# A change to a kernel

A Trainium2 kernel in raw Bass. Each change is traced through the code before it is run; then its result is given, and at the end why.

## The inputs

From the reference program:

~~~python
D_MODEL = 1024
BATCH = 1
SEQ = 256
DEPTH = 2
DEC_BATCH = 8
DEC_SEQ = 8
PAST_LEN = 2048
PAGE_SIZE = 128
CHUNK = 128
D_A = D_MODEL // 2
CH_A = 128
G_A = D_A // CH_A
D_B = D_MODEL // 2
EXPAND_B = 128
H_B = D_B // EXPAND_B
DK_B = EXPAND_B
DV_B = D_B // H_B
HGRN_CHUNK = 64
SPLITS = [D_A, D_A, D_B, D_B, D_B, D_B, D_MODEL, D_MODEL]
IN_COLS = sum(SPLITS)
D_FF = ((8 * D_MODEL // 3 + 127) // 128) * 128
N_EXPERTS = 8
TOP_K = 2
N_DENSE = (DEPTH + 1) // 2
N_MOE = DEPTH // 2
EPS = 1e-6
kernel_name = "gmlp_hgrn2_gated_hybrid_step"
_drawn_inputs = setup_inputs
def setup_inputs(seed: int = 0) -> dict:
    key = jax.random.key(seed)
    ks = jax.random.split(key, 24)
    f32 = jnp.float32
    def nrm(k, shape, scale):
        return jax.random.normal(k, shape, f32) * scale
    def gain(k, shape):
        return 1.0 + 0.05 * jax.random.normal(k, shape, f32)
    return {
        "x_prompt": nrm(ks[0], (BATCH, SEQ, D_MODEL), 1.0),
        "x_sample": nrm(ks[1], (DEC_BATCH, DEC_SEQ, D_MODEL), 1.0),
        "state_hgrn": nrm(ks[2], (DEPTH, DEC_BATCH, H_B, DK_B, DV_B), 0.5),
        "norm_mix_g": gain(ks[3], (DEPTH, D_MODEL)),
        "w_in": nrm(ks[4], (DEPTH, D_MODEL, IN_COLS), D_MODEL ** -0.5),
        "ln_v_g": gain(ks[5], (DEPTH, D_A)),
        "ln_v_b": nrm(ks[6], (DEPTH, D_A), 0.02),
        "w_spatial": nrm(ks[7], (DEPTH, G_A, CHUNK, CHUNK), CHUNK ** -0.5),
        "b_spatial": gain(ks[8], (DEPTH, G_A, CHUNK)),
        "lower_bounds": nrm(ks[9], (DEPTH, D_B), 0.5),
        "hgrn_norm_g": gain(ks[10], (DEPTH, D_B)),
        "w_branch_a": nrm(ks[11], (DEPTH, D_A, D_MODEL), D_A ** -0.5),
        "w_branch_b": nrm(ks[12], (DEPTH, D_B, D_MODEL), D_B ** -0.5),
        "w_out": nrm(ks[13], (DEPTH, D_MODEL, D_MODEL), D_MODEL ** -0.5),
        "norm_ffn_g": gain(ks[14], (DEPTH, D_MODEL)),
        "dense_w_gate": nrm(ks[15], (N_DENSE, D_MODEL, D_FF), D_MODEL ** -0.5),
        "dense_w_up": nrm(ks[16], (N_DENSE, D_MODEL, D_FF), D_MODEL ** -0.5),
        "dense_w_down": nrm(ks[17], (N_DENSE, D_FF, D_MODEL), D_FF ** -0.5),
        "router_w": nrm(ks[18], (N_MOE, D_MODEL, N_EXPERTS), D_MODEL ** -0.5),
        "moe_w_gate": nrm(ks[19], (N_MOE, N_EXPERTS, D_MODEL, D_FF), D_MODEL ** -0.5),
        "moe_w_up": nrm(ks[20], (N_MOE, N_EXPERTS, D_MODEL, D_FF), D_MODEL ** -0.5),
        "moe_w_down": nrm(ks[21], (N_MOE, N_EXPERTS, D_FF, D_MODEL), D_FF ** -0.5),
        "final_norm_g": gain(ks[22], (D_MODEL,)),
    }
def setup_inputs(seed=0):
    import zlib
    import numpy as np
    out = dict(_drawn_inputs(seed))
    spreads = {}
    factors = {}
    for name, (base, spread) in spreads.items():
        noise = np.random.default_rng([zlib.crc32(name.encode()), seed]).standard_normal(out[name].shape)
        drawn = base * np.exp(spread * noise) if base else spread * noise
        out[name] = __import__('jax').numpy.asarray(drawn.astype(out[name].dtype))
    for name, factor in factors.items():
        out[name] = (out[name] * factor).astype(out[name].dtype)
    return out
~~~

## The kernel

This version passes the check below. Parts that the changes do not touch are left out, as marked.

~~~python
import concourse.bass as bass
from concourse import mybir
from contextlib import ExitStack
def hybrid_trunk_program(nc, A, OUT):
    F = mybir.dt.float32
    R = mybir.dt.float32r
    I32 = mybir.dt.int32
    U32 = mybir.dt.uint32
    ALU = mybir.AluOpType
    ACT = mybir.ActivationFunctionType
    D = A["x_prompt"].shape[2]
    TP = A["x_prompt"].shape[1]
    NSEQ, LS = A["x_sample"].shape[0], A["x_sample"].shape[1]
    T = TP + NSEQ * LS
    LAYERS = A["w_in"].shape[0]
    KD = D // 128
    DA = A["ln_v_g"].shape[1]
    H = DA // 128
# ... lines 19 to 21 left out
    TOK = [(0, 128), (128, 128), (256, 64)]
    NT = len(TOK)
    STAT = [(t0, 0) if sz == 128 else (t0 + sz - 128, 128 - sz) for t0, sz in TOK]
    CH = 64
    NPC = TP // CH
    PAIRS = TP // 128
    EPS = 1e-6
    LEVELS = [32, 16, 8, 4, 2, 1]
# ... lines 30 to 33 left out
    PIECE = CHUNK // 2
    RING = 2 * AHEAD
# ... lines 36 to 70 left out
    for L in range(LAYERS):
        for sec, i in MIX:
# ... lines 73 to 113 left out
    def place(name, shape, dt=F, offset=None):
        size = 4
        for s in shape[1:]:
            size *= s
        if offset is None:
            offset = at[0]
            at[0] += -(-size // 32) * 32
        return nc.alloc_sbuf_tensor_at(name, shape, dt, offset=offset)
    raw = place("weights_raw", [128, RING, PIECE])
    whi = place("weights_high", [128, RING, PIECE], R)
    wlo = place("weights_low", [128, RING, PIECE], R)
# ... lines 125 to 128 left out
    xh = place("moving_high", [128, KD, T], R)
    xl_at = at[0]
    xl = place("moving_low", [128, KD, T], R)
    ident = place("identity", [128, 128])
    ones = place("ones", [128, 128])
    upper = place("upper_ones", [128, 128])
    iota = place("iota_row", [128, 128])
# ... lines 136 to 141 stand in the diff
    r8 = place("row_spread", [LS, NSEQ * LS])
    eps_t = place("eps", [128, 1])
    NROW = 2 * LAYERS * KD + 2 * LAYERS * H
    prow = place("param_rows", [NROW, 128])
    prm = place("param_columns", [128, NROW])
# ... lines 147 to 152 left out
    lng = place("ln_gain", [128, DA])
    lnb = place("ln_shift", [128, DA])
# ... lines 155 to 172 left out
    def later(name, shape, dt, offset):
        return place(name, shape, dt, offset)
# ... lines 175 to 180 left out
    V = later("value", [128, NT, DA], F, o); o += 4 * NT * DA
# ... lines 182 to 184 left out
    sc = later("scores", [128, PAIRS, H, 128], F, o)
    scs = later("scores_sample", [64, H, 64], F, o + 4 * PAIRS * H * 128); o += 4 * PAIRS * H * 128 + 4 * H * 64
    z_at = o
    Z = later("level_product", [128, H, T], F, o); o += W5
    e_at = o
    E = later("level_decay", [128, H, T], F, o); o += W5
    Q = later("query", [128, H, T], F, o); o += W5
    k_at = o
    K = later("key", [128, H, T], F, o); o += W5
    g_at = o
    G = later("log_decay", [128, H, T], F, o); o += W5
    kdt = later("key_decayed_tok", [128, NT, DA], F, o)
    o += 4 * NT * DA
    QE = later("query_decayed", [128, H, T], F, o); o += W5
# ... lines 199 to 205 stand in the diff
    blo = later("b_low", [128, H, T], R, g_at)
    xt = later("x_rows", [128, NT, D], F, z_at)
    rh = later("scaled_high", [128, KD, T], R, region)
    rl = later("scaled_low", [128, KD, T], R, region + 2 * W5)
    fh = later("hidden_high", [128, KF, T], R, region)
# ... lines 211 to 254 left out
    bank = [ctx.enter_context(nc.psum_tensor(f"bank{i}", [128, 512], F)) for i in range(8)]
# ... lines 256 to 310 left out
    kdt_ready = sem("key_decayed_tok_ready")
# ... lines 312 to 325 left out
    upd_psum = sem("state_update_psum")
# ... lines 327 to 332 left out
    vex_ready = sem("value_by_sequence_ready")
# ... lines 334 to 427 left out
    def base(L):
# ... lines 429 to 449 left out
    def _(sp):
        sp.dma_start(xt[:, 0:PAIRS, :], A["x_prompt"][0].rearrange("(t p) d -> p t d", p=128)).then_inc(x_in[0], 16)
        sp.dma_start(xt[0:64, PAIRS, :], A["x_sample"].rearrange("b j d -> (b j) d")).then_inc(x_in[1], 16)
# ... lines 453 to 482 left out
    def _(pool):
        links = [0]
        def link(ins):
            links[0] += 1
            ins.then_inc(pool_link, 1)
            pool.wait_ge(pool_link, links[0])
# ... lines 489 to 496 left out
        nc.gpsimd.affine_select(out=ident[:], in_=ident[:], compare_op=ALU.not_equal, fill=1.0, base=0,
                                pattern=[[-1, 128]], channel_multiplier=1).then_inc(first_ready, 1)
        pool.wait_ge(first_ready, 3)
        link(nc.gpsimd.affine_select(out=upper[:], in_=ones[:], compare_op=ALU.is_ge, fill=0.0, base=0,
                                     pattern=[[1, 128]], channel_multiplier=-1))
# ... lines 502 to 510 left out
        link(nc.gpsimd.affine_select(out=lmask[:, 0, :], in_=lmask[:, 0, :], compare_op=ALU.not_equal, fill=1.0, base=0,
                                     pattern=[[-1, 128]], channel_multiplier=1))
        for n, lv in enumerate(LEVELS):
# ... lines 514 to 516 left out
            link(nc.gpsimd.affine_select(out=v, in_=v, compare_op=ALU.is_ge, fill=0.0, base=0,
                                         pattern=[[-2 * lv, nb], [0, 2 * lv]], channel_multiplier=1))
            link(nc.gpsimd.affine_select(out=v, in_=v, compare_op=ALU.is_ge, fill=0.0, base=lv - 1,
                                         pattern=[[2 * lv, nb], [0, 2 * lv]], channel_multiplier=-1))
        link(nc.gpsimd.memset(smask[:], 1.0))
        link(nc.gpsimd.memset(smask[:, 0:TP:CH], 0.0))
        link(nc.gpsimd.memset(smask[:, TP:T:LS], 0.0))
        link(nc.gpsimd.memset(bmask[:], 1.0))
        link(nc.gpsimd.affine_select(out=bmask[:], in_=bmask[:], compare_op=ALU.is_ge, fill=0.0, base=0,
# ... lines 526 to 539 stand in the diff
        for L in range(LAYERS):
            pool.wait_ge(layer_in, 64 * (L + 1))
            pool.wait_ge(vn_ready, NT * (L + 1))
            pool.dma_start(OUT["v_rows"][L].rearrange("b j c -> (b j) c"), vn[0:64, PAIRS, :]).then_inc(vrow_out, 16)
            pool.wait_ge(lev_diff, NLEV * (L + 1))
            load_s0(L, 0)
            pool.wait_ge(lev_prod, NLEV * (L + 1))
            pool.wait_ge(score_psum, score_count(L, 1))
            pool.wait_ge(act_emptied, tile[(L, "value", NT - 1)][3])
# ... lines 549 to 552 left out
            pool.wait_ge(state_ready, NPC * (L + 1))
# ... lines 554 to 574 left out
        pool.dma_start(HN[0:TP, 0:HALF].rearrange("(t p) d -> p t d", p=128), hn[:, 0:PAIRS, 0:HALF]).then_inc(hn_first, 16)
        pool.dma_start(HN[TP:T, 0:HALF], hn[0:64, PAIRS, 0:HALF]).then_inc(hn_first, 16)
# ... lines 577 to 584 left out
        pool.dma_start(SUM[0:TP].rearrange("(t p) d -> p t d", p=128), acc[:, 0:PAIRS, :]).then_inc(y_added, 16)
        pool.dma_start(SUM[TP:T], acc[0:64, PAIRS, :]).then_inc(y_added, 16)
# ... lines 587 to 590 left out
        def scatter_add():
            pool.indirect_dma_start(out=SUM, out_offset=bass.IndirectOffsetOnAxis(ap=idx_s[:, 0:1], axis=0), in_=Y[:],
                                    in_offset=None, compute_op=ALU.add).then_inc(y_added, 16)
# ... lines 594 to 605 left out
        for t, (t0, sz) in enumerate(TOK):
            pool.dma_start(acc[0:sz, t, :], SUM[t0:t0 + sz]).then_inc(acc_in[t], 16)
        extra_blocks(pool, extra)
    @block.scalar
    def _(act):
        links = [0]
        fn = nc.scalar.activation
        def link(ins):
            links[0] += 1
            ins.then_inc(act_link, 1)
            act.wait_ge(act_link, links[0])
        def split_high(c, half):
# ... lines 618 to 622 left out
            fn(whi[:, p % RING, 0:n], raw[:, p % RING, 0:n], ACT.Copy).then_inc(high_done, 1)
# ... lines 624 to 635 left out
        def scaled_high_part(n, j):
            act.wait_ge(scaled_ready, KD * (n - 1) + j + 1)
            fn(scaled_operands(n)[0][:, j, :], xn[:, j, :], ACT.Copy).then_inc(scaled_high, 1)
        def norm(n, parts=True, after_root=None, midway=None):
# ... lines 640 to 645 left out
            if parts:
                for j in range(KD):
                    if midway and j == KD // 2:
                        midway()
                    if n == 2:
                        act.wait_ge(pe_mark, mark_after[2 * base(n // 2) + j // (KD // 2)])
                    act.wait_ge(xn_ready, KD * n + j + 1)
                    fn(xh[:, j, :], xn[:, j, :], ACT.Copy).then_inc(xh_ready, 1)
        def empties(L, sec, j, out, f, psz=128, cols=T, scale=1.0):
            b, mark = tile[(L, sec, j)][0:2]
            act.wait_ge(pe_mark, mark)
            fn(out, bank[b][0:psz, 0:cols], f, scale=scale).then_inc(act_emptied, 1)
        def normed_rows(hf_):
            for t, (_, sz) in enumerate(TOK):
                act.wait_ge(hn_psum, NT * hf_ + t + 1)
                fn(hn[0:sz, t, 512 * hf_:512 * hf_ + 512], bank[4 + t][0:sz, :], ACT.Copy).then_inc(y_ready, 1)
        nc.scalar.preload_act_table(ACT.Sqrt)
        act.wait_ge(first_ready, 3)
        for j in range(KD):
            square(0, j)
            if j % 2:
                fn(h[:, j, :], bank[j % 4][:, 0:T], ACT.Copy).then_inc(h_odd, 1)
# ... lines 668 to 676 left out
        for L in range(LAYERS):
            if L:
                norm(2 * L)
            for i, (sec, part) in enumerate(MIX):
# ... lines 681 to 688 left out
                if i == B_AT:
                    for hd in range(H):
                        act.wait_ge(b_ready, H * L + hd + 1)
                        fn(bhi[:, hd], Q[:, hd], ACT.Copy).then_inc(b_high, 1)
                if sec == "forget":
                    for j in (2 * part, 2 * part + 1):
                        empties(L, sec, j, G[:, j, :], ACT.Copy)
                elif sec == "q":
# ... lines 697 to 704 stand in the diff
                        act.wait_ge(s0_out[1], 16 * L)
                    for j, (_, sz) in enumerate(TOK):
                        empties(L, sec, j, vn[0:sz, j, :], ACT.Gelu, sz, DA)
                elif sec == "u":
                    for j in (2 * part, 2 * part + 1):
                        empties(L, sec, j, u[:, j, :], ACT.Gelu)
                elif sec == "gate_a":
                    for j in (2 * part, 2 * part + 1):
                        empties(L, sec, j, xn[:, j, :], ACT.Tanh, scale=0.5)
                elif sec == "out_gate":
                    if part == 0:
                        act.wait_ge(a_ready, H * (L + 1))
                    for j in (2 * part, 2 * part + 1):
                        empties(L, sec, j, u[:, j, :], ACT.Silu)
# ... lines 719 to 721 left out
                if i == DECAYS_AT:
# ... lines 723 to 726 left out
                    fn(Z[:], Z[:], ACT.Exp).then_inc(gap_exp, 1)
# ... lines 728 to 747 left out
                if i == GATES_AT:
# ... lines 749 to 756 left out
                    link(fn(Z[:], G[:], ACT.Abs))
                    link(fn(Z[:], Z[:], ACT.Exp, scale=-1.0))
                    fn(E[:], Z[:], ACT.Ln, bias=1.0).then_inc(softplus_a, 1)
                if i == KEYS_AT:
# ... lines 761 to 763 left out
                    else:
                        act.wait_ge(lb_ready, 2)
                        for j in range(H):
                            ins = fn(K[:, j], E[:, j], ACT.Exp, bias=lbt[:, 2, j:j + 1])
                        ins.then_inc(key_ready, 1)
                        act.wait_ge(bound_arg, L)
                        link(fn(QE[:], Z[:], ACT.Abs))
# ... lines 771 to 779 stand in the diff
                    act.wait_ge(lev_diff, NLEV * L + li + 1)
                    fn(E[:, :, 0:n], E[:, :, 0:n], ACT.Exp).then_inc(lev_exp, 1)
                if MIX_AT <= i < MIX_AT + H:
                    g = i - MIX_AT
                    act.wait_ge(a_ready, H * L + g + 1)
                    fn(ahi[:, g], u[:, g], ACT.Copy).then_inc(a_high, 1)
                if i == OUT_AT:
                    for hd in range(H):
                        act.wait_ge(o_psum, H * L + hd + 1)
                        fn(Q[:, hd, :], bank[4 + hd][:, 0:T], ACT.Copy).then_inc(o_ready, 1)
# ... lines 790 to 793 left out
                if sec == "branch_b":
                    for j in range(4 * part, 4 * part + 4):
                        act.wait_ge(merged_ready, KD * L + j + 1)
                        fn(xh[:, j, :], xn[:, j, :], ACT.Copy, scale=0.5).then_inc(merged_high, 1)
            if L % 2 == 0:
# ... lines 799 to 803 left out
                for i, (sec, part) in enumerate(FFN):
# ... lines 805 to 823 left out
                    if sec == "up":
                        for j in (0, 1):
                            act.wait_ge(dve_emptied, tile[(L, "up", 2 * part + j)][3])
                            fn(fh[:, 2 * part + j, :], hf[:, j, :], ACT.Copy).then_inc(hid_high, 1)
        normed_rows(1)
        act.wait_ge(y_ready, NO)
        act.dma_start(HN[0:TP, 512:D].rearrange("(t p) d -> p t d", p=128), hn[:, 0:PAIRS, 512:D]).then_inc(hn_out, 16)
        act.dma_start(HN[TP:T, 512:D], hn[0:64, PAIRS, 512:D]).then_inc(hn_out, 16)
# ... lines 832 to 835 left out
        for n, (t, hf_) in enumerate(OUTS):
            act.wait_ge(sum_psum, n + 1)
            fn(acc[0:TOK[t][1], t, 512 * hf_:512 * hf_ + 512], bank[ROW_BANK[n % 3]][0:TOK[t][1], :], ACT.Copy).then_inc(
# ... lines 839 to 842 left out
        def expert_in_high(item):
            for hh in range(2):
                act.wait_ge(xg_psum, 2 * item + hh + 1)
                fn(xeh[:, 4 * hh:4 * hh + 4, :], bank[hh][:], ACT.Copy).then_inc(xg_high, 1)
        def hidden_high(item, j):
            ts = group_tiles(j)
            act.wait_ge(het_psum, NG * item + j + 1)
            fn(heh[:, ts[0]:ts[-1] + 1, :], bank[4 + j % 2][:, 0:128 * len(ts)], ACT.Copy).then_inc(heh_ready, 1)
        def high_of(item, i, half):
# ... lines 852 to 855 left out
            fn(whi[:, p % RING, 0:n], raw[:, p % RING, 0:n], ACT.Copy).then_inc(high_done, 1)
        def chunk(item, i, last, ahead):
# ... lines 858 to 878 left out
            if kind == "down" and j == PICK_AT and not ahead:
# ... lines 880 to 883 left out
                fn(pick_t[:], bank[0][:, 0:T], ACT.Copy).then_inc(pickt_ready, 1)
            if i == NEC - 1 and not ahead:
                act.wait_ge(kept, item + 1)
                for hh in range(2):
# ... lines 888 to 891 left out
                    fn(yh[:, 512 * hh:512 * hh + 512], bank[DOWN_BANK + hh][:], ACT.Copy, scale=gate_s[:, 0:1]).then_inc(
                        y_ready, 1)
            if i == NEC - 1 and ahead:
                act.wait_ge(pe_mark, 2 * NEC * item + (MB + 2 * NEC))
                act.wait_ge(kept, item + 1)
                for hh in range(2):
                    fn(Y[:, 512 * hh:512 * hh + 512], bank[DOWN_BANK + hh][:], ACT.Copy, scale=gate_s[:, 0:1]).then_inc(
# ... lines 899 to 922 left out
    def _(dve):
        links = [0]
        v = nc.vector
        def link(ins):
            links[0] += 1
            ins.then_inc(dve_link, 1)
            dve.wait_ge(dve_link, links[0])
        def split_low(c, half):
# ... lines 931 to 933 left out
            v.tensor_tensor(wlo[:, p % RING, 0:n], raw[:, p % RING, 0:n],
                            whi[:, p % RING, 0:n].bitcast(F), ALU.subtract).then_inc(low_done, 1)
        def add_square(n, j):
# ... lines 937 to 941 left out
            else:
                dve.wait_ge(summed, KD * n + j)
                v.tensor_tensor(ssum[:], ssum[:], sq[:, j % 2, :], ALU.add).then_inc(summed, 1)
        def scale_residual(n, j):
            col = (P_FFN if n % 2 else P_MIX) + KD * (n // 2) + j
            v.tensor_scalar(xn[:, j, :], h[:, j, :], prm[:, col:col + 1], None, ALU.mult).then_inc(scaled_ready, 1)
        def scaled_low_part(n, j):
            high, low = scaled_operands(n)
            dve.wait_ge(scaled_high, KD * (n - 1) + j + 1)
            v.tensor_tensor(low[:, j, :], xn[:, j, :], high[:, j, :].bitcast(F), ALU.subtract).then_inc(scaled_low, 1)
        def first_outputs_divided(out, L, sec):
            for j in (0, 1):
                dve.wait_ge(act_emptied, tile[(L, sec, j)][3])
                v.tensor_tensor(out[:, j, :], out[:, j, :], bank[4][:, 0:T], ALU.mult).then_inc(scaled_out, 1)
        def norm(n, parts=True, after_inverse=None, midway=None):
# ... lines 957 to 962 left out
            for j in range(KD + 1):
                if midway and j == KD // 2:
                    midway()
                if j < KD:
                    v.scalar_tensor_tensor(out=xn[:, j, :], in0=h[:, j, :], scalar=prm[:, col + j:col + j + 1],
                                           in1=bank[4][:, 0:T], op0=ALU.mult, op1=ALU.mult).then_inc(xn_ready, 1)
# ... lines 969 to 972 left out
        def waits_tile(L, sec, j):
            b, mark, _, _, _ = tile[(L, sec, j)]
            dve.wait_ge(pe_mark, mark)
            return bank[b]
        def add_residual(L, sec, j):
            b = waits_tile(L, sec, j)
            v.tensor_tensor(h[:, j, :], h[:, j, :], b[:, 0:T], ALU.add).then_inc(dve_emptied, 1)
# ... lines 980 to 999 left out
        link(v.scalar_tensor_tensor(out=lbt[:, 1], in0=lbt[:, 0], scalar=0.0, in1=lbt[:, 4], op0=ALU.min,
                                    op1=ALU.subtract))
        v.tensor_tensor(lbt[:, 2], lbt[:, 1], lbt[:, 0], ALU.subtract).then_inc(lb_ready, 1)
        for L in range(LAYERS):
# ... lines 1004 to 1008 left out
            def merged_low_part(j, L=L):
                dve.wait_ge(merged_high, KD * L + j + 1)
                v.scalar_tensor_tensor(out=xl[:, j, :], in0=xn[:, j, :], scalar=0.5, in1=xh[:, j, :].bitcast(F),
                                       op0=ALU.mult, op1=ALU.subtract).then_inc(merged_low, 1)
            for i, (sec, part) in enumerate(MIX):
                c = base(L) + i
                split_low(c + AHEAD, 0)
                if sec == "branch_a":
                    for j in range(4 * part, 4 * part + 4):
                        b = waits_tile(L, sec, j)
                        dve.wait_ge(act_emptied, tile[(L, "gate_a", j)][3])
                        v.scalar_tensor_tensor(out=xn[:, j, :], in0=xn[:, j, :], scalar=1.0, in1=b[:, 0:T], op0=ALU.add,
                                               op1=ALU.mult).then_inc(dve_emptied, 1)
                if sec == "branch_b":
                    for j in range(4 * part, 4 * part + 4):
                        b = waits_tile(L, sec, j)
                        dve.wait_ge(act_emptied, tile[(L, "gate_b", j)][3])
                        v.scalar_tensor_tensor(out=tmp[:, j % 2, :], in0=gb[:, j, :], scalar=1.0, in1=b[:, 0:T], op0=ALU.add,
                                               op1=ALU.mult).then_inc(dve_emptied, 1)
                        dve.wait_ge(dve_emptied, tile[(L, sec, j)][3])
                        v.tensor_tensor(xn[:, j, :], xn[:, j, :], tmp[:, j % 2, :], ALU.add).then_inc(merged_ready, 1)
# ... lines 1030 to 1033 left out
                if sec == "w_out":
                    for j in (2 * part, 2 * part + 1):
# ... lines 1036 to 1039 left out
                        else:
                            v.tensor_scalar(xn[:, j, :], h[:, j, :], prm[:, P_FFN + KD * L + j:P_FFN + KD * L + j + 1],
                                            None, ALU.mult).then_inc(xn_ready, 1)
# ... lines 1043 to 1047 left out
                if i == KEYS_AT:
                    dve.wait_ge(softplus_a, L + 1)
                    link(v.scalar_tensor_tensor(out=Z[:], in0=G[:], scalar=0.0, in1=E[:], op0=ALU.min, op1=ALU.subtract))
                    v.tensor_tensor(E[:], Z[:], G[:], ALU.subtract).then_inc(logsig_ready, 1)
# ... lines 1052 to 1056 left out
                if i == SUMS_AT:
# ... lines 1058 to 1064 left out
                    for j in range(H):
                        v.tensor_tensor_scan(G[:, j], smask[:], Z[:, j], 0.0, ALU.mult, ALU.add).then_inc(cum_ready, 1)
# ... lines 1067 to 1116 left out
                if SCORES_AT <= i < SCORES_AT + NLEV:
                    li = i - SCORES_AT
                    n = tokens_of(LEVELS[li])
                    ea, eb, _ = halves(E, LEVELS[li], n)
                    za, zb, _ = halves(Z, LEVELS[li], n)
                    ka, _, _ = halves(K, LEVELS[li], n)
                    _, qb, _ = halves(Q, LEVELS[li], n)
# ... lines 1124 to 1130 left out
                if SCORES_AT <= i + 1 < SCORES_AT + NLEV:
# ... lines 1132 to 1134 left out
                    ea, eb, _ = halves(E, LEVELS[li], n)
# ... lines 1136 to 1171 left out
                if MIX_AT <= i < MIX_AT + H:
# ... lines 1173 to 1183 left out
                    v.tensor_tensor(u[:, g], u[:, g], t1, ALU.mult).then_inc(a_ready, 1)
                    dve.wait_ge(a_high, H * L + g + 1)
                    v.tensor_tensor(alo[:, g], u[:, g], ahi[:, g].bitcast(F), ALU.subtract).then_inc(a_low, 1)
                if i == STATES_AT:
                    for n in range(NPC):
                        dve.wait_ge(upd_psum, NPC * L + n + 1)
# ... lines 1190 to 1193 left out
                        dve.wait_ge(state_ready, NPC * L + n)
# ... lines 1195 to 1215 left out
            if L % 2 == 0:
                norm(2 * L + 1)
                for i, (sec, part) in enumerate(FFN):
# ... lines 1219 to 1222 left out
                    if sec == "up":
                        for j in (0, 1):
# ... lines 1225 to 1230 left out
                            v.tensor_tensor(hf[:, j, :], b[:, 0:T], sg[:, j, :], ALU.mult).then_inc(dve_emptied, 1)
# ... lines 1232 to 1249 left out
        for t, (_, sz) in enumerate(TOK):
            ins = v.max(top[0:sz, t], bank[7][0:sz, NE * t:NE * t + NE])
        link(ins)
        for t, (_, sz) in enumerate(TOK):
# ... lines 1254 to 1259 left out
        v.tensor_tensor(mk[:], m1[:], m2[:], ALU.add).then_inc(chosen_ready, 1)
# ... lines 1261 to 1264 left out
        v.tensor_tensor(slot[:], bank[0][:, 0:NT * NE].rearrange("p (t e) -> p t e", e=NE), mk[:], ALU.mult).then_inc(
            shift_done, 1)
        def gates():
# ... lines 1268 to 1271 left out
            v.tensor_tensor(g1[:, 1], g1[:, 0], rcol[:], ALU.mult).then_inc(top_ready, 1)
# ... lines 1273 to 1287 left out
        def choose(item, e, shifts=1):
# ... lines 1289 to 1293 left out
            v.tensor_tensor(pick[:], iota1[:].unsqueeze(1).broadcast_to([128, NT, CAP]),
                            slot[:, :, bass.ds(e, 1)].broadcast_to([128, NT, CAP]), ALU.is_equal).then_inc(pick_ready, 1)
        def rows_of_slots(item):
# ... lines 1297 to 1302 left out
            v.tensor_tensor(idx[:], bank[DOWN_BANK][:, 0:1], own_row[:], ALU.add).then_inc(idx_ready, 1)
# ... lines 1304 to 1325 left out
        def low_of(item, i, half):
# ... lines 1327 to 1329 left out
            v.tensor_tensor(wlo[:, p % RING, 0:n], raw[:, p % RING, 0:n],
                            whi[:, p % RING, 0:n].bitcast(F), ALU.subtract).then_inc(low_done, 1)
        def rows_back(item):
            for hh in range(2):
                hs = slice(512 * hh, 512 * hh + 512)
                dve.wait_ge(y_ready, 2 * item + (NO + hh + 1))
                v.scalar_tensor_tensor(out=yl[:, hs], in0=bank[DOWN_BANK + hh][:], scalar=gate_s[:, 0:1],
                                       in1=yh[:, hs].bitcast(F), op0=ALU.mult, op1=ALU.subtract).then_inc(yl_ready, 1)
            for n, (t, hf_) in enumerate(BACK):
# ... lines 1339 to 1342 left out
                v.tensor_tensor(acc[0:sz, t, hs], acc[0:sz, t, hs], bank[n][0:sz, :], ALU.add).then_inc(back_added, 1)
        def chunk(item, i, last, ahead, e=None):
# ... lines 1345 to 1348 left out
            if kind == "up" and closed:
# ... lines 1350 to 1353 left out
                v.scalar_tensor_tensor(out=He[:, c0:c0 + cols], in0=bank[1 + 2 * (j % 2)][:, 0:cols], scalar=rnow[:, 0:1],
                                       in1=sge[:, j % 2, 0:cols], op0=ALU.mult, op1=ALU.mult).then_inc(he_ready, 1)
# ... lines 1356 to 1393 left out
        with dve.If(any_extra(dve)):
            with dve.Fori(1, BLOCKS) as b:
                dve.wait_ge(pick_ready, NE)
                dve.wait_ge(shift_done, b)
                v.tensor_scalar(slot[:], slot[:], -float(CAP), None, ALU.add).then_inc(shift_done, 1)
# ... lines 1399 to 1416 left out
        v.tensor_tensor_reduce(out=He[:, 0:D], in0=acc[:, 0], in1=acc[:, 0], scale=1.0, scalar=0.0, op0=ALU.mult,
                               op1=ALU.add, accum_out=ssf[:, 0:1]).then_inc(fsq_ready, 1)
        for n, t in enumerate(ENDS):
# ... lines 1420 to 1422 left out
            v.scalar_tensor_tensor(out=acc[0:sz, t], in0=acc[0:sz, t], scalar=rf[0:sz, t:t + 1], in1=gfin[0:sz],
                                   op0=ALU.mult, op1=ALU.mult).then_inc(fout_ready, 1)
    @block.tensor
    def _(pe):
        mm = nc.tensor.matmul
        def opens(L, sec, t):
            b, _, _, _, prev = tile[(L, sec, t)]
# ... lines 1430 to 1432 left out
        def products(L, sec, c, tiles, first, last, mh, ml, k0=0, ready=None, between=None):
            _, kt, cols = chunks[c]
# ... lines 1435 to 1452 left out
        def products_as_normed(L, sec, c, tiles, ns):
            _, kt, cols = chunks[c]
            for half in range(2):
# ... lines 1456 to 1460 left out
                for q in range(kt // 2):
                    k = half * (kt // 2) + q
                    w = [slice(q * cols + 128 * n, q * cols + 128 * n + 128) for n in range(len(tiles))]
                    b = [bank[tile[(L, sec, t)][0]] for t in tiles]
                    pe.wait_ge(xh_ready, KD * ns + k + 1)
                    for n in range(len(tiles)):
                        mm(b[n][:, 0:T], whi[:, p % RING, w[n]], xh[:, k, :], start=k == 0, stop=False)
                        mm(b[n][:, 0:T], wlo[:, p % RING, w[n]], xh[:, k, :], start=False, stop=False)
                    pe.wait_ge(xl_ready, KD * ns + k + 1)
                    for n in range(len(tiles)):
                        ins = mm(b[n][:, 0:T], whi[:, p % RING, w[n]], xl[:, k, :], start=False, stop=k == KD - 1)
                        if k == KD - 1 or k == kt // 2 - 1 and n == len(tiles) - 1:
                            ins.then_inc(pe_mark, 1)
        def row_products(L, sec, c, part):
            for half in range(2):
                p = 2 * c + half
# ... lines 1477 to 1488 stand in the diff
            for _ in range(count):
                nc.tensor.transpose(bank[5][:, 0:128], ident[:], ident[:])
        def mean_square(n):
            if n == 0:
                turn_identity(KEEP[0])
            pe.wait_ge(summed, KD * (n + 1))
            for t, (s0_, _) in enumerate(STAT):
                ins = mm(bank[4][:, t:t + 1], ssum[:, s0_:s0_ + 128], ones[:, 0:1], start=True, stop=True)
            ins.then_inc(stat_psum, 1)
        def spread_root(n):
# ... lines 1499 to 1501 left out
            for t, (t0, sz) in enumerate(TOK):
# ... lines 1503 to 1508 left out
        def products_as_scaled(L, sec, c, tiles, n):
            _, kt, cols = chunks[c]
            high, low = scaled_operands(n)
# ... lines 1512 to 1546 left out
        nc.tensor.transpose(bank[7][:, 0:NROW], prow[:], ident[0:NROW, 0:NROW]).then_inc(prm_psum, 1)
# ... lines 1548 to 1569 left out
        for L in range(LAYERS):
# ... lines 1571 to 1579 left out
            for i, (sec, part) in enumerate(MIX):
# ... lines 1581 to 1604 left out
                if i == 0:
# ... lines 1606 to 1609 left out
                    for g in range(H):
                        ins = nc.tensor.transpose(bank[7][:, 128 * g:128 * g + 128], wsp[:, g, :], ident[:])
                    ins.then_inc(wst_psum, 1)
                if i == 2:
                    pe.wait_ge(wst_ready, L + 1)
                    pe.wait_ge(consts_ready, 1)
                    for g in range(H):
                        ins = mm(bank[7][0:64, 64 * g:64 * g + 64], r8[:],
                                 wst[0:LS, g, 0:LS].unsqueeze(1).broadcast_to([LS, NSEQ, LS]), start=True, stop=True)
                    ins.then_inc(wsd_psum, 1)
                if i == TURN_AT:
                    pe.wait_ge(kdec_ready, L + 1)
# ... lines 1622 to 1629 stand in the diff
                    if li == 0:
                        pe.wait_ge(act_emptied, tile[(L, "q", H - 1)][3])
                        pe.wait_ge(key_ready, L + 1)
                        lhs, rhs = K, Q
                    else:
                        pe.wait_ge(kdt_ready, NT * (L + 1))
                        pe.wait_ge(lev_prod, NLEV * L + li)
                        pe.wait_ge(score_ready, score_count(L, li))
                        lhs, rhs = Z, Z
                    lv = ([0] + LEVELS)[li]
                    for p in range(SCORES if lv <= LS // 2 else PAIRS):
                        t0, sz = TOK[p]
                        for hd in range(H):
                            ins = mm(bank[4 + p][0:sz, sz * hd:sz * hd + sz], lhs[:, hd, t0:t0 + sz],
                                     rhs[:, hd, t0:t0 + sz], start=True, stop=True)
                        ins.then_inc(score_psum, 1)
                if MIX_AT <= i < MIX_AT + H:
# ... lines 1647 to 1650 left out
                    else:
                        pe.wait_ge(a_ready, H * L + g)
                    for t, (t0, sz) in enumerate(TOK):
                        w = wst[:, g, :] if t < PAIRS else wsd[:, g, :]
                        ins = mm(bank[7][:, t0:t0 + sz], vn[0:sz, t, 128 * g:128 * g + 128], w, start=True, stop=True)
                    ins.then_inc(mix_psum, 1)
# ... lines 1657 to 1669 stand in the diff
                        b = bank[4 + hd]
                        cs = slice(128 * hd, 128 * hd + 128)
                        for p in range(PAIRS):
                            mm(b[:, 128 * p:128 * p + 128], V[:, p, cs], sc[:, p, hd, :], start=p == 0, stop=False)
                        for n in range(1, NPC):
                            S = (S12 if n - 1 < 2 else S34)[:, (n - 1) % 2]
                            mm(b[:, CH * n:CH * n + CH], S[:, hd], QE[:, hd, CH * n:CH * n + CH], start=False, stop=False)
                        mm(b[:, TP:T], V[0:64, PAIRS, cs], scs[:, hd, :], start=False, stop=True).then_inc(o_psum, 1)
                if SAMPLE_AT <= i < SAMPLE_AT + H:
                    hd = i - SAMPLE_AT
                    cs = slice(128 * hd, 128 * hd + 128)
# ... lines 1681 to 1684 left out
                    else:
                        pe.wait_ge(o_ready, H * (L + 1))
                    for b in range(NSEQ):
                        ins = mm(bank[6][:, LS * b:LS * b + LS], st[:, b, :], QE[:, hd, TP + LS * b:TP + LS * b + LS],
                                 start=b == 0, stop=b == NSEQ - 1, skip_group_check=True)
# ... lines 1690 to 1696 stand in the diff
                    pe.wait_ge(osq_ready, H * L + hd + 1)
                    for t, (s0_, _) in enumerate(STAT):
                        n = NT * hd + t
                        ins = mm(bank[7][:, n:n + 1], sq[:, hd % 2, s0_:s0_ + 128], ones[:, 0:1], start=True, stop=True)
                    ins.then_inc(ostat_psum, 1)
# ... lines 1702 to 1727 left out
        for t, (_, sz) in enumerate(TOK):
# ... lines 1729 to 1762 left out
        def chunk(item, i, ahead):
# ... lines 1764 to 1768 left out
            for half in range(2):
# ... lines 1770 to 1773 left out
                for q in range(kt // 2):
                    kk = k0 + half * (kt // 2) + q
                    if kind == "down":
                        if kk % 4 == 0:
                            pe.wait_ge(hel_ready, NG * item + (kk // 4 + 1))
# ... lines 1779 to 1786 left out
                    else:
                        if j == 0 and kk % 4 == 0:
                            pe.wait_ge(xg_low, 2 * item + (kk // 4 + 1))
# ... lines 1790 to 1809 left out
            if i == NEC - 1 and not ahead:
                pe.wait_ge(pickt_ready, item - (NE - 2))
                for n, (t, hf_) in enumerate(BACK):
                    t0, sz = TOK[t]
# ... lines 1814 to 1825 left out
        for t, (t0, sz) in enumerate(TOK):
# ... lines 1827 to 1830 left out
        for n, (t, hf_) in enumerate(OUTS):
            t0, sz = TOK[t]
# ... lines 1833 to 1854 left out
    arrays, ins, outs = {}, {}, {}
    for name, a in inputs.items():
        arrays["in_" + name] = np.ascontiguousarray(a)
        ins[name] = nc.dram_tensor("in_" + name, a.shape, mybir.dt.float32, kind="ExternalInput").ap()
# ... lines 1859 to 1863 left out
~~~

## The check

Each version is built for the chip and then run in the instruction-level simulator with its race detector on. The run must end, and the outputs must be finite and agree with the reference within bounds. A version can fail by a data race, a semaphore race, a deadlock, NaN or inf, wrong values, a read of memory that it has not written, or a refusal by the build. The simulator fills memory that was never written with NaN and refuses most reads of bytes that still belong to an earlier tile.

## Change 1, to the kernel above

~~~diff
--- before.py
+++ after.py
@@ -136,6 +136,9 @@
     lmask = place("level_masks", [128, len(LEVELS) + 1, 128], I32)
     smask = place("scan_keep", [128, T])
     bmask = place("sequence_mask", [64, NSEQ])
+    HS = NSEQ // 2
+    hmask = place("half_sequence_mask", [128, HS])
+    hmask2 = place("half_sequence_mask_upper", [128, HS])
     iota1 = place("iota_from_one", [128, 128])
     own_row = place("own_row", [128, 1])
     tok_back = place("token_minus_end", [128, NT])
@@ -199,7 +202,7 @@
     assert o <= nc.sbuf_usable_end, (o, nc.sbuf_usable_end)
     S12 = later("state_1_2", [128, 2, H, 128], F, e_at)
     S34 = later("state_3_4", [128, 2, H, 128], F, z_at)
-    vex = later("value_by_sequence", [64, NSEQ, 128], F, k_at)
+    vex = later("value_by_sequence", [128, HS, 128], F, k_at)
     s0 = [later(f"state_sample_{n}", [128, NSEQ, 128], F, q)
           for n, q in enumerate((g_at, vn_at, e_at, vn_at + 4 * NT * DA))]
     bhi = later("b_high", [128, H, T], R, k_at)
@@ -526,14 +529,21 @@
                                      pattern=[[-LS, NSEQ]], channel_multiplier=1))
         link(nc.gpsimd.affine_select(out=bmask[:], in_=bmask[:], compare_op=ALU.is_ge, fill=0.0, base=LS - 1,
                                      pattern=[[LS, NSEQ]], channel_multiplier=-1))
+        for m, row0 in ((hmask, 0), (hmask2, 64 + HS * LS)):
+            link(nc.gpsimd.memset(m[:], 1.0))
+            link(nc.gpsimd.affine_select(out=m[:], in_=m[:], compare_op=ALU.is_ge, fill=0.0, base=-row0,
+                                         pattern=[[-LS, HS]], channel_multiplier=1))
+            link(nc.gpsimd.affine_select(out=m[:], in_=m[:], compare_op=ALU.is_ge, fill=0.0, base=row0 + LS - 1,
+                                         pattern=[[LS, HS]], channel_multiplier=-1))
+        link(nc.gpsimd.tensor_tensor(hmask[:], hmask[:], hmask2[:], ALU.add))
         nc.gpsimd.tensor_copy(r8[:].rearrange("p (b t) -> p b t", t=LS),
                               ident[0:LS, 0:LS].unsqueeze(1).broadcast_to([LS, NSEQ, LS])).then_inc(consts_ready, 1)
         def load_s0(L, hd):
             pool.dma_start(s0[hd][:], A["state_hgrn"][L, :, hd].rearrange("b p v -> p b v")).then_inc(s0_in[hd], 16)
         def spread_values(L, hd):
-            values = V[0:64, PAIRS, 128 * hd:128 * hd + 128]
-            nc.gpsimd.tensor_tensor(vex[:], values.unsqueeze(1).broadcast_to([64, NSEQ, 128]),
-                                    bmask[:].unsqueeze(2).broadcast_to([64, NSEQ, 128]), ALU.mult).then_inc(vex_ready, 1)
+            values = V[:, PAIRS, 128 * hd:128 * hd + 128]
+            nc.gpsimd.tensor_tensor(vex[:], values.unsqueeze(1).broadcast_to([128, HS, 128]),
+                                    hmask[:].unsqueeze(2).broadcast_to([128, HS, 128]), ALU.mult).then_inc(vex_ready, 1)
         layer_params(0)
         pool.dma_start(rw[:], A["router_w"][0].rearrange("(k p) e -> p k e", p=128)).then_inc(router_in, 16)
         pool.wait_ge(consts_ready, 1)
@@ -697,8 +707,8 @@
                     for j in (2 * part, 2 * part + 1):
                         empties(L, sec, j, Q[:, j, :], ACT.Silu)
                 elif sec == "value" and part == 1:
-                    for j, (_, sz) in enumerate(TOK):
-                        empties(L, sec, j, V[0:sz, j, :], ACT.Copy, sz, DA)
+                    for j in range(NT):
+                        empties(L, sec, j, V[:, j, :], ACT.Copy, 128, DA)
                 elif sec == "v" and part == 1:
                     if L:
                         act.wait_ge(vrow_out, 16 * L)
@@ -771,9 +781,9 @@
                         link(fn(QE[:], QE[:], ACT.Exp, scale=-1.0))
                         fn(QE[:], QE[:], ACT.Ln, bias=1.0).then_inc(softplus_b, 1)
                 if i == TURN_AT:
-                    for j, (_, sz) in enumerate(TOK):
+                    for j in range(NT):
                         act.wait_ge(kdt_psum, NT * L + j + 1)
-                        fn(kdt[0:sz, j, :], bank[4 + j][0:sz, :], ACT.Copy).then_inc(kdt_ready, 1)
+                        fn(kdt[:, j, :], bank[4 + j][:], ACT.Copy).then_inc(kdt_ready, 1)
                 if SCORES_AT <= i + 1 < SCORES_AT + NLEV:
                     li = i + 1 - SCORES_AT
                     n = tokens_of(LEVELS[li])
@@ -1477,12 +1487,18 @@
                 pe.wait_ge(low_done, p + 1)
                 for t, (t0, sz) in enumerate(TOK):
                     b = opens(L, sec, t) if part == 0 and half == 0 else bank[tile[(L, sec, t)][0]]
+                    twice = sec == "value" and sz < 128
+                    osz = 2 * sz if twice else sz
                     for q in range(2):
                         w = slice(q * DA, (q + 1) * DA)
                         kk = 4 * part + 2 * half + q
-                        mm(b[0:sz, :], xh[:, kk, t0:t0 + sz], whi[:, p % RING, w], start=kk == 0, stop=False)
-                        mm(b[0:sz, :], xh[:, kk, t0:t0 + sz], wlo[:, p % RING, w], start=False, stop=False)
-                        ins = mm(b[0:sz, :], xl[:, kk, t0:t0 + sz], whi[:, p % RING, w], start=False, stop=kk == KD - 1)
+                        high, low = xh[:, kk, t0:t0 + sz], xl[:, kk, t0:t0 + sz]
+                        if twice:
+                            high = high.unsqueeze(1).broadcast_to([128, 2, sz])
+                            low = low.unsqueeze(1).broadcast_to([128, 2, sz])
+                        mm(b[0:osz, :], high, whi[:, p % RING, w], start=kk == 0, stop=False)
+                        mm(b[0:osz, :], high, wlo[:, p % RING, w], start=False, stop=False)
+                        ins = mm(b[0:osz, :], low, whi[:, p % RING, w], start=False, stop=kk == KD - 1)
                     if part == 1 and half or t == NT - 1:
                         ins.then_inc(pe_mark, 1)
         def turn_identity(count):
@@ -1622,8 +1638,10 @@
                     pe.wait_ge(score_ready, score_count(L, 1))
                     for t, (t0, sz) in enumerate(TOK):
                         for hd in range(H):
-                            ins = nc.tensor.transpose(bank[4 + t][0:sz, 128 * hd:128 * hd + 128],
-                                                      Z[:, hd, t0:t0 + sz], ident[:])
+                            rows_ = Z[:, hd, t0:t0 + sz]
+                            if sz < 128:
+                                rows_ = rows_.unsqueeze(1).broadcast_to([128, 2, sz])
+                            ins = nc.tensor.transpose(bank[4 + t][:, 128 * hd:128 * hd + 128], rows_, ident[:])
                         ins.then_inc(kdt_psum, 1)
                 if i == DIAGONAL_AT or SCORES_AT < i <= SCORES_AT + NLEV:
                     li = max(0, i - SCORES_AT)
@@ -1657,13 +1675,14 @@
                 if i == STATES_AT:
                     pe.wait_ge(score_ready, NSCORE * (L + 1))
                     pe.wait_ge(a_ready, H * (L + 1))
-                    for n in range(NPC):
-                        p0 = CH * (n % 2)
+                    for p in range(PAIRS):
                         for hd in range(H):
                             cs = slice(128 * hd, 128 * hd + 128)
-                            ins = mm(bank[4 + n][:, cs], kdt[p0:p0 + CH, n // 2, cs], V[p0:p0 + CH, n // 2, cs],
-                                     start=True, stop=True)
-                        ins.then_inc(upd_psum, 1)
+                            for c in (0, 1):
+                                ps = slice(CH * c, CH * c + CH)
+                                ins = mm(bank[4 + 2 * p + c][:, cs], kdt[ps, p, cs], V[ps, p, cs], start=True, stop=True)
+                                if hd == H - 1:
+                                    ins.then_inc(upd_psum, 1)
                 if i == OUT_AT:
                     pe.wait_ge(state_ready, NPC * (L + 1))
                     for hd in range(H):
@@ -1690,7 +1709,8 @@
                     ins.then_inc(so_psum, 1)
                     pe.wait_ge(vex_ready, H * L + hd + 1)
                     for b in (0, 1):
-                        ins = mm(bank[4 + b][:], kdt[0:64, PAIRS, cs], vex[:, 4 * b:4 * b + 4, :], start=True, stop=True)
+                        bs = slice(64 * b, 64 * b + 64)
+                        ins = mm(bank[4 + b][:], kdt[bs, PAIRS, cs], vex[bs], start=True, stop=True)
                     ins.then_inc(su_psum, 1)
                 if SAMPLE_AT < i <= SAMPLE_AT + H:
                     hd = i - SAMPLE_AT - 1
~~~

### Trace

**Step 1. Hunks in order.**
1. Two masks, `hmask` and `hmask2`, each [128, HS] with HS = 4, are placed in SBUF.
2. `vex` goes from [64, 8, 128] to [128, 4, 128], still at `k_at`.
3. Pool builds both masks and adds them. `spread_values` now reads `V[:, PAIRS, ...]` on 128 partitions.
4. ACT empties all 128 rows of the value tiles into V.
5. ACT copies all 128 rows of banks 4, 5 and 6 into `kdt`.
6. `row_products` doubles the stationary columns of value tile 2 and writes 128 rows.
7. The `kdt` transposes double the columns of tile 2.
8. The state-update matmuls are reordered over banks 4 to 7. `upd_psum` is still incremented.
9. The sample update takes rows 0-63 for b = 0 and rows 64-127 for b = 1, into banks 4 and 5.

**Step 2. Masks.** With LS = 8, the first select keeps p - row0 - 8b >= 0. The second keeps row0 + 7 - p + 8b >= 0.
- `hmask`, row0 = 0: b = 0 keeps partitions 0-7, b = 1 keeps 8-15, b = 3 keeps 24-31.
- `hmask2`, row0 = 64 + 4*8 = 96: b = 0 keeps 96-103, b = 3 keeps 120-127.

Upper row 64 + j holds sample token j if the duplication works. Rows 96-103 are then tokens 32-39, which is sequence 4. So the sum selects sequence b below and sequence 4 + b above. Rows 32-95 are zero in every column, as they should be: lower tokens 32-63 and upper tokens 0-31 belong to the other half.

Every select and memset, and the final add, goes through `link`, which waits for its own completion. Each Pool read of a mask therefore follows a finished write, and the Q7 cores' lack of mutual ordering does no harm. `tensor_tensor` here has SBUF operands only, so Pool may run it. The added `pool_link` increments are counted by `links[0]`, so the target follows them.

**Step 3. Space.** Each mask takes 16 bytes, rounded to 32, for 64 bytes in all. `vex` falls from 4096 to 2048 bytes per partition at a fixed offset. The limit assertion cannot be totalled from the printed lines, but the growth is tiny.

**Step 4. Value rows.** For section "value", t = 2: sz = 64, `twice` is true, osz = 128. `high.unsqueeze(1).broadcast_to([128, 2, sz])` gives stationary columns m = 64c + j. Output row 64c + j is then the product for token j, for c = 0 and 1. Trips:
- part 0, half 0, q = 0: kk = 0, `start` true on all 128 rows.
- part 0, half 1, q = 1: kk = 3, accumulating on the same rows.
- part 1, half 1, q = 1: kk = 7, `stop` true on the third product.

The clear at kk = 0 covers four quadrants, the same four that every later product writes. Tile 2's bank is entered through `opens`, as before. Section "v" keeps osz = 64, and its `empties` call still passes sz.

Is a stationary operand with a zero-step middle dimension legal? Its partition comes from dim 0, and the later dims are element steps [0, 2] and [1, 64], 128 columns in total. The Trainium skill's SBUF page describes operands as a start address with step and count pairs, which admits this. The printed code broadcasts only a moving operand, in the `wsd` matmul. A builder check on a stationary one cannot be seen, and this remains a risk.

**Step 5. V and its readers.** `empties(L, sec, j, V[:, j, :], ACT.Copy, 128, DA)` waits for the tile's `pe_mark`, then reads 128 x 512 from a bank written in all 128 rows. Tiles 0 and 1 already had sz = 128. Pool waits `act_emptied >= tile[(L, "value", NT - 1)][3]` before the spreading, and tile 2 is the last value tile. So V rows 64-127 are written before they are first read. The output matmul still uses `V[0:64, PAIRS, cs]`, which is unaltered.

**Step 6. Turned keys.** At t = 2 the input is `Z[:, hd, 256:320]` seen as [128, 2, 64], and the output is bank 6, [128, 128] for each head. Rows j and 64 + j both carry token j. The identity is 128 x 128 and the input has 128 partitions, so the contraction fits. All four heads precede the `kdt_psum` increment, and ACT waits for NT*L + 3 before copying the full bank. No stale row of bank 6 reaches `kdt`. Whether the `transpose` call accepts a three-dimensional input depends on builder code that is not printed. The element count agrees with the output.

**Step 7. State updates.** Printed order for p = 0: hd 0 writes bank 4 from rows 0-63, then bank 5 from rows 64-127, and so on to hd 3. For p = 1 the same goes to banks 6 and 7. Old n equals 2p + c, and bank 4 + n matches. At hd = 3 the increments come in the order c = 0, c = 1, giving 1, 2, then 3, 4.

DVE waits NPC*L + n + 1. At count 1, are all heads of bank 4 finished? Yes: hd 3, c = 0 is the last write there, and the TensorE page states that matmuls end in program order. DVE may read bank 4 while PE finishes bank 5, which is a different bank.

The PSUM page warns that two row tiles must not write one bank at once. Here rows 0-63 always go to the even bank and rows 64-127 to the odd one, so the overlap is between separate banks. Are banks 5 to 7 entered too early now? The two waits, `score_ready` and `a_ready`, stand before the whole loop and cover every bank that the loop uses, as they did under the older order. Each matmul is its own closed group on its own columns, so a cleared bit costs nothing.

**Step 8. Sample update.** For b = 1 the operands are `kdt[64:128, PAIRS, cs]` and `vex[64:128]`, the latter [64, 4, 128], i.e. 512 moving columns into bank 5. Both start at partition 64. Row 64 + j pairs key token j with value token j masked to sequence 4 + b'. Bank 5 thus holds sequences 4-7, exactly what `vex[:, 4:8, :]` gave before. Bank 4 holds 0-3. The DVE consumer's layout is therefore unchanged.

`su_psum` sits on the b = 1 matmul only. The two row tiles may overlap in time, but completion is in program order, so b = 0 has ended too.

**Step 9. Aliasing at `k_at`.** `vex` now also writes partitions 64-127 of K's bytes. Pool waits for `lev_prod` NLEV*(L + 1), so DVE's reads of K are over, and for `score_psum` at `score_count(L, 1)`, so the diagonal products that read K have ended. Both are whole-tensor conditions. `bhi` covers these bytes later on all partitions; the lines ordering Pool's reuse of `vex` between heads are left out, but the semaphores concerned count whole instructions and their number has not changed.

**Step 10. Weighing.** No value, count or order fault follows from the printed lines. The riskiest new access is the upper half of `kdt` and V tile 2, closed by the doubled stationary columns together with the full-bank ACT copies. The remaining doubt is builder acceptance of the broadcast operand in `transpose` and as stationary data. The forecast is a pass, with a build refusal as the leading alternative.

Verdict before the run: it passes the check (chance of passing: 80 in 100).

### Result

The version was refused by the build.

~~~text
AssertionError: matmul: the stationary operand (lhsT) lowers to [[2560, 128], [0, 2], [1, 64]], which must be a [K, M] pattern with exactly one free dimension (got 3 dims including the partition dim); slice or rearrange lhsT so its free dims merge (the compiler back end: "RHS AP can only have one free dimension")
  line 1881, in kernel: hybrid_trunk_program(nc, ins, outs)
  line 1435, in hybrid_trunk_program: @block.tensor
  line 1599, in _: row_products(L, sec, c, part)
  line 1499, in row_products: mm(b[0:osz, :], high, whi[:, p % RING, w], start=kk == 0, stop=False)
~~~

## Trying a fix

The builder allows a stationary operand one free dimension. In `row_products`, `high` for value tile 2 is `xh[:, kk, t0:t0 + sz]` broadcast to [128, 2, 64]. It lowers to [[2560, 128], [0, 2], [1, 64]]: 128 partitions at the row pitch of KD * T = 2560 elements, then a repeat and 64 tokens, which no single step can express. The `twice` lines set this off. Step 4 left exactly this as a risk. The `rows_` broadcast is the same slip, since a transpose's data is the stationary side. A repair that keeps the masks and `vex` must put sample values and keys into rows 64-127 without a repeated stationary dimension. Upper column tiles would be another way, but the Trainium skill's PSUM page says that float32r matmuls force the whole column group. Two DMAs on Pool avoid that question: they copy rows 0-63 of V and `kdt`, and finish before the first spread. The masks, `vex` and the row-tiled updates stay.

~~~diff
--- before.py
+++ after.py
@@ -313,4 +313,5 @@
     kdt_psum = sem("key_decayed_psum")
     kdt_ready = sem("key_decayed_tok_ready")
+    rows_twice = sem("sample_rows_twice")
     var_ready = sem("ln_var_ready")
     dev_ready = sem("ln_deviation_ready")
@@ -557,4 +558,8 @@
             pool.wait_ge(score_psum, score_count(L, 1))
             pool.wait_ge(act_emptied, tile[(L, "value", NT - 1)][3])
+            pool.wait_ge(kdt_ready, NT * (L + 1))
+            pool.dma_start(V[64:128, PAIRS, :], V[0:64, PAIRS, :]).then_inc(rows_twice, 16)
+            pool.dma_start(kdt[64:128, PAIRS, :], kdt[0:64, PAIRS, :]).then_inc(rows_twice, 16)
+            pool.wait_ge(rows_twice, 32 * (L + 1))
             spread_values(L, 0)
             pool.wait_ge(mix_psum, H * (L + 1))
@@ -708,6 +713,6 @@
                         empties(L, sec, j, Q[:, j, :], ACT.Silu)
                 elif sec == "value" and part == 1:
-                    for j in range(NT):
-                        empties(L, sec, j, V[:, j, :], ACT.Copy, 128, DA)
+                    for j, (_, sz) in enumerate(TOK):
+                        empties(L, sec, j, V[0:sz, j, :], ACT.Copy, sz, DA)
                 elif sec == "v" and part == 1:
                     if L:
@@ -782,7 +787,7 @@
                         fn(QE[:], QE[:], ACT.Ln, bias=1.0).then_inc(softplus_b, 1)
                 if i == TURN_AT:
-                    for j in range(NT):
+                    for j, (_, sz) in enumerate(TOK):
                         act.wait_ge(kdt_psum, NT * L + j + 1)
-                        fn(kdt[:, j, :], bank[4 + j][:], ACT.Copy).then_inc(kdt_ready, 1)
+                        fn(kdt[0:sz, j, :], bank[4 + j][0:sz, :], ACT.Copy).then_inc(kdt_ready, 1)
                 if SCORES_AT <= i + 1 < SCORES_AT + NLEV:
                     li = i + 1 - SCORES_AT
@@ -1488,16 +1493,10 @@
                 for t, (t0, sz) in enumerate(TOK):
                     b = opens(L, sec, t) if part == 0 and half == 0 else bank[tile[(L, sec, t)][0]]
-                    twice = sec == "value" and sz < 128
-                    osz = 2 * sz if twice else sz
                     for q in range(2):
                         w = slice(q * DA, (q + 1) * DA)
                         kk = 4 * part + 2 * half + q
-                        high, low = xh[:, kk, t0:t0 + sz], xl[:, kk, t0:t0 + sz]
-                        if twice:
-                            high = high.unsqueeze(1).broadcast_to([128, 2, sz])
-                            low = low.unsqueeze(1).broadcast_to([128, 2, sz])
-                        mm(b[0:osz, :], high, whi[:, p % RING, w], start=kk == 0, stop=False)
-                        mm(b[0:osz, :], high, wlo[:, p % RING, w], start=False, stop=False)
-                        ins = mm(b[0:osz, :], low, whi[:, p % RING, w], start=False, stop=kk == KD - 1)
+                        mm(b[0:sz, :], xh[:, kk, t0:t0 + sz], whi[:, p % RING, w], start=kk == 0, stop=False)
+                        mm(b[0:sz, :], xh[:, kk, t0:t0 + sz], wlo[:, p % RING, w], start=False, stop=False)
+                        ins = mm(b[0:sz, :], xl[:, kk, t0:t0 + sz], whi[:, p % RING, w], start=False, stop=kk == KD - 1)
                     if part == 1 and half or t == NT - 1:
                         ins.then_inc(pe_mark, 1)
@@ -1639,8 +1638,6 @@
                     for t, (t0, sz) in enumerate(TOK):
                         for hd in range(H):
-                            rows_ = Z[:, hd, t0:t0 + sz]
-                            if sz < 128:
-                                rows_ = rows_.unsqueeze(1).broadcast_to([128, 2, sz])
-                            ins = nc.tensor.transpose(bank[4 + t][:, 128 * hd:128 * hd + 128], rows_, ident[:])
+                            ins = nc.tensor.transpose(bank[4 + t][0:sz, 128 * hd:128 * hd + 128],
+                                                      Z[:, hd, t0:t0 + sz], ident[:])
                         ins.then_inc(kdt_psum, 1)
                 if i == DIAGONAL_AT or SCORES_AT < i <= SCORES_AT + NLEV:
~~~

The stationary operands of the value products and of the turned keys repeat no dimension any more. Pool waits for `act_emptied` and `kdt_ready` before the copies and for 32 per layer after them, so `vex_ready` also carries the finished `kdt` rows to PE. The turning precedes the level products for which Pool already waits, so no cycle of waits should form. The new semaphore and a left-out spread placed earlier are the risks, along with a fault that the refusal hid. A pass is likelier than not. Chance of passing: 82 in 100.

The patched version passed the check.

The run confirms that one free dimension cures the build refusal, and that the two waited copies supply rows 64-127. The patched version was not run on a chip. The transpose hunk was never tested alone. The patch gives up doubling on PE and puts both copies, with waits, ahead of Pool's spreads. Writing the turned keys to partitions 64-127 directly was not tried.

## Why change 1 failed

The message itself gives the rule: a matmul's stationary operand is a [K, M] pattern with exactly one free dimension. Two free dimensions merge only where the outer step equals the inner extent, here 64; a repetition has an outer step of 0. Before the change, `xh[:, kk, t0:t0 + sz]` and `Z[:, hd, t0:t0 + sz]` were plain slices with one free dimension of unit step, so the rule was met.

On a chip. The build refuses this version, so no program exists and nothing reaches a chip.

The trace in hindsight. Step 4 went wrong. It wrote down the deciding pattern, "[0, 2] and [1, 64], 128 columns in total", then let the SBUF page's general step and count pairs stand for permission. That page describes operands in general; the message is stricter for the stationary operand. Step 6 met the same pattern in the transpose, left the builder's answer open and checked the contraction size and the element count, neither of which tests the rule. Step 10 ranked a build refusal second, although it was the actual result.

The printed code held a sign. For `wsd`, the stationary operand `r8[:]` has its repetition written out by `nc.gpsimd.tensor_copy(r8[:].rearrange("p (b t) -> p b t", t=LS), ...)`, while the moving operand `wst[0:LS, g, 0:LS]` is simply broadcast. Step 4 noticed that only a moving operand is broadcast and did not ask why the stationary one is copied out. The counts in steps 2, 7 and 8 hold on recount, and the patched version, which keeps those parts, passed.

To carry over. When a change repeats or reshapes the stationary operand of a matmul, lower its access pattern by hand and check that the free dimensions merge into one; a zero-step broadcast ahead of a run of columns does not.
